# A change to a kernel

A Trainium2 kernel in raw Bass. Each change is traced through the code before it is run; then its result is given, and at the end why.

## The inputs

From the reference program:

~~~python
D_MODEL = 1024
BATCH = 1
SEQ = 256
DEPTH = 2
HEAD_DIM = 64
N_DIFF_HEADS = 4
DIFF_V_DIM = 2 * HEAD_DIM
DIFF_QK = N_DIFF_HEADS * 2 * HEAD_DIM
DIFF_WIDTH = N_DIFF_HEADS * DIFF_V_DIM
N_FOX_HEADS = 8
FOX_WIDTH = N_FOX_HEADS * HEAD_DIM
N_BUCKETS = 32
MAX_DISTANCE = 128
Q_BLOCK = 128
N_KEYS = 128
N_EXPERTS = N_KEYS * N_KEYS
PEER_HEADS = 8
PEER_TOPK = 16
PEER_QDIM = 256
PEER_HALF = PEER_QDIM // 2
TOKEN_BLOCK = 128
EPS = 1e-6
IN_SIZES = (DIFF_QK, DIFF_QK, DIFF_WIDTH, FOX_WIDTH, FOX_WIDTH, FOX_WIDTH, N_FOX_HEADS, D_MODEL, D_MODEL)
IN_WIDTH = sum(IN_SIZES)
N_META = 16
BLOCK = 128
MLA_HEADS = 4
Q_LORA = 256
KV_LORA = 256
QK_NOPE = 128
QK_ROPE = 64
QK_HEAD = QK_NOPE + QK_ROPE
V_HEAD = 128
MLA_WIDTH = MLA_HEADS * V_HEAD
RET_HEADS = 4
RET_HEAD = 128
RET_WIDTH = RET_HEADS * RET_HEAD
MIX_WIDTH = MLA_WIDTH + RET_WIDTH
IN_SIZES_2 = (Q_LORA, KV_LORA, QK_ROPE, RET_WIDTH, RET_WIDTH, RET_WIDTH, RET_WIDTH)
N_IN = sum(IN_SIZES_2)
ROPE_BASE = 10000.0
def setup_inputs(seed=0):
    out = dict(first_inputs(seed))
    for name, value in second_inputs(seed + 1).items():
        if name != "x":
            out[name + "_2"] = value
    return out
def setup_inputs(seed=0):
    import zlib
    import numpy as np
    out = dict(_drawn_inputs(seed))
    spreads = {}
    factors = {'norm2_g': 4.837,
     'q_a_norm_g_2': 6.656,
     'kv_a_norm_g_2': 2.85,
     'q_norm_g_2': 6.089,
     'k_norm_g_2': 6.881,
     'mla_out_norm_g_2': 3.222,
     'ret_norm_g_2': 5.749,
     'ret_norm_b_2': 5.63,
     'ffn_norm_g_2': 3.385}
    for name, (base, spread) in spreads.items():
        noise = np.random.default_rng([zlib.crc32(name.encode()), seed]).standard_normal(out[name].shape)
        drawn = base * np.exp(spread * noise) if base else spread * noise
        out[name] = __import__('jax').numpy.asarray(drawn.astype(out[name].dtype))
    for name, factor in factors.items():
        out[name] = (out[name] * factor).astype(out[name].dtype)
    return out
~~~

## The kernel

This version passes the check below. Parts that the changes do not touch are left out, as marked.

~~~python
import math
from contextlib import ExitStack
import numpy as np
import concourse.bass as bass
from concourse import mybir
ALU = mybir.AluOpType
ACT = mybir.ActivationFunctionType
AX = mybir.AxisListType
F32 = mybir.dt.float32
U32 = mybir.dt.uint32
P = 128
D = 1024
KC = D // P
SEQ = 256
META = 16
T2 = SEQ + META
DEPTH = 2
# ... lines 18 to 31 left out
MH = 4
RH = 4
# ... lines 34 to 53 left out
K2_D, K2_CR, K2_SR, K2_CM, K2_SM, K2_MASK = 0, 1088, 1360, 1632, 1904, 2176
# ... lines 55 to 80 left out
GROUPS_TILE = PAIRS * GROUPS
# ... lines 82 to 106 left out
        + [17, 18, 19, 20, 21, 22, 23, 24] + [25, 26, 28, 30])
STEPS_A = len(SLOT)
UNIT = {2 * h + 1: h for h in range(DH)} | {2 * DH + h: DH + h for h in range(FH)}
# ... lines 110 to 122 stand in the diff
UNITS2 = [(t, l) for t in range(2) for l in range(DEPTH)]
FREED2 = {"fbc": ("b_f", KC), "kpe": ("b_kp", 1), "bc2": ("b_bc", 1), "rqA": ("b_rot", 1), "rqB": ("b_rot", 2),
          "rkA": ("b_rot", 3), "rkB": ("b_rot", 4),
          "rv": ("b_rv", 1), "rvm": ("b_rv", 2), "rgA": ("b_rg", 1), "rgB": ("b_rg", 2), "mbA": ("b_y", 2), "mbB": ("b_y", 4),
          "rbA": ("b_ty", 2), "rbB": ("b_ty", 4)}
FREED2.update({f"out{c}": ("b_x", i + 1) for i, c in enumerate("ABCD")})
FREED2.update({f"dn{c}": ("b_x", c + 5) for c in range(KC)})
FREED2.update({f"g{j}": ("b_g", j + 1) for j in range(1, FC // 2)})
FREED2.update({f"u{j}": ("b_act", j + 1) for j in range(1, FC // 2)})
FREED2.update({"g0": ("b_raw", 1), "u0": ("b_raw", 2)})
EVACS2 = {(t, l): [n for n in groups2(t, l) if n not in FREED2] for t, l in UNITS2}
S_USES = {0: ["meta", "m0", "m1", "m2", "m3", "r0", "r1", "r2", "r3"], 1: ["m0", "m1", "m2", "m3", "r0", "r1", "r2", "r3"]}
O_USES = ["m0", "m1", "r0", "m2", "r1", "m3", "r2", "r3"]
TURNS2 = {0: ["meta", "m0", "m1", "m2", "m3"], 1: ["m0", "m1", "m2", "m3"]}
# ... lines 137 to 147 stand in the diff
EARLY = (4,)
def group_order():
    units = [[(v, n) for n in groups2(t, l)] for v, (t, l) in enumerate(UNITS2)]
    early, units[2] = units[2][:len(EARLY)], units[2][len(EARLY):]
    for n, k in zip(early, EARLY):
        at = units[1].index((1, f"dn{k}"))
# ... lines 154 to 162 left out
def wide(k):
    return min(P, 512 // k)
# ... lines 165 to 174 left out
    out, done, at = [], 0, 0.0
# ... lines 176 to 188 left out
def program(nc, x_in, meta_in, ws, c1_in, c2_in, fin_g, rel, k1_in, k2_in, euv, out):
    with ExitStack() as ctx:
        def sem(name):
            return ctx.enter_context(nc.semaphore(name))
        def bank(name):
            return ctx.enter_context(nc.psum_tensor(name, [P, 512], F32))
        def tensors(stack):
            def sb(name, shape, dt=F32):
                return stack.enter_context(nc.sbuf_tensor(name, shape, dt))
            return sb
        def part(buf, at, *shape):
            n = math.prod(shape)
            v = buf[:, at:at + n]
            names = "abc"[:len(shape)]
            if len(shape) == 1:
                return v
            return v.rearrange(f"p ({' '.join(names)}) -> p {' '.join(names)}",
                               **{k: s for k, s in zip(names, shape)})
        used = {}
# ... lines 208 to 210 left out
            def sb(n, shape, dt=F32):
                used[name] += math.prod(shape[1:])
                return base(n, shape, dt)
            return sb
        sb = tensors(ctx)
# ... lines 216 to 219 left out
        ones = sb("ones", [P, 1])
# ... lines 221 to 253 left out
            more = sb("more", [P, MORE, 2 * D])
            w3 = more[:, :, :].rearrange("p a n -> p (a n)")
        sb = region(ctx, "second")
# ... lines 257 to 263 stand in the diff
        hB = sb("hB", [P, KC, T0])
        stb = sb("stb", [P, 176])
        gq = sb("gq", [P, 2])
        rgb = sb("rgb", [P, 8])
        with ExitStack() as ffn:
            sf = tensors(ffn)
            actT = sf("actT", [P, FC, T0])
            gt = sf("gt", [P, 2, 2, T0])
        cq = sb("cq", [P, 4, T0])
# ... lines 273 to 279 stand in the diff
        bcs = sb("bcs", [P, T0])
        soft0, turned0 = soft[:, 0:6 * T0], soft[:, 6 * T0:]
        sqx = xr = part(soft, 0, KC, T0)
        gs = part(soft, KC * T0, 2, T0)
# ... lines 284 to 296 stand in the diff
            row = sb("row", [P, ROWS, 2 * D])
            diag = sb("diag", [P, 2 * DIAG_SLOTS, P])
            acc = sb("acc", [P, D])
            h2n = sb("h2n", [P, 2, D])
            sil0, rot0 = part(h2n[:, 0, :], 0, RH, T0), part(h2n[:, 0, :], RH * T0, 2, T0)
            sq2_0 = part(h2n[:, 0, :], 0, KC, P)
# ... lines 303 to 311 left out
            gvec = row[0:DH, 1, 0:384]
            toeplitz = part(row[:, 2, :], 0, DH, 256)
# ... lines 314 to 320 stand in the diff
            late_rows = sb("late_rows", [P, KC * P])
            sil1, rot1, sq2_1 = part(late_rows, 0, RH, P), part(late_rows, RH * P, 2, P), part(late_rows, 0, KC, P)
# ... lines 323 to 328 left out
        S = [bank("s0"), bank("s1")]
# ... lines 330 to 332 left out
        B = {n: sem(n) for n in PER_UNIT}
# ... lines 334 to 346 left out
        def window_order(lead, attend, experts, layer2):
# ... lines 348 to 363 left out
            for k in range((1 - lead) * TURN):
                next(e)
                yield
            units = [layer2(v) for v in range(2 * DEPTH)]
            for k in last_order():
                next(e if k == "rows" else units[k])
# ... lines 370 to 375 stand in the diff
            def __init__(self, u):
                self.u, self.l, self.tt = u, u // 2, u % 2
            def at(self, name, k):
                return self.u * PER_TILE[name] + k
            def wait(self, eng, name, k):
                eng.wait_ge(A[name], self.at(name, k))
            def inc(self, ins, name):
                ins.then_inc(A[name], 1)
            def filled(self, eng, group):
                self.wait(eng, "a_pj", GA[group] + 1)
            def evacuated(self, eng, group):
                sem_, k = FREED[group]
                self.wait(eng, sem_, k)
            def bank(self, group):
                return PA[(self.u * NG + GA[group]) % 2]
        class Unit:
# ... lines 392 to 404 left out
            def wait(self, eng, name, k):
                eng.wait_ge(B[name], self.at(name, k))
            def inc(self, ins, name):
                ins.then_inc(B[name], 1)
                self.made[name] = self.made.get(name, 0) + 1
            def q(self, group):
                return PLACE2[self.v, group]
            def filled(self, eng, group):
                eng.wait_ge(A["a_pj"], UNITS * NG + self.q(group) + 1)
            def evacuated(self, eng, group):
                sem_, k = self.freed[group]
                self.wait(eng, sem_, k)
            def bank(self, group):
                return (PA + EA)[self.q(group) % RING2]
            def squared(self, eng, name):
                self.wait(eng, "b_sq", squares2(self.l).index(name) + 1)
            def rooted(self, eng, name):
                self.wait(eng, "b_r", roots2(self.l).index(name) + 1)
            def s_use(self, name):
                return S_USES[self.t].index(name)
            def check(self, names):
                for n in names:
                    if self.made.get(n, 0) != per_unit(n, self.t, self.l):
                        print("COUNT", self.v, n, self.made.get(n, 0), "declared", per_unit(n, self.t, self.l))
                        assert False, n
# ... lines 430 to 445 left out
        def _(sp):
            sp.dma_start(xT[:, :, META:T2], x_in).then_inc(x_full, 16)
            sp.dma_start(cols[:, 0:NC1], c1_in[0, :, :]).then_inc(a_cols, 16)
            for n in range(UNITS * TILES1):
# ... lines 450 to 454 left out
                if n == 8:
                    sp.dma_start(xT[:, :, 0:META], meta_in).then_inc(meta_full, 16)
                    sp.dma_start(fing[:], fin_g).then_inc(meta_full, 16)
            for n in range(2 * DEPTH * TILES2):
# ... lines 459 to 470 left out
                sp.dma_start(w[:, 0:c], ws[DEPTH * TILES1 + n // TILES2 % DEPTH * TILES2 + i, :, 0:c]).then_inc(full, 16)
            for t in range(2):
                for k in range(0, KC, KC // 2):
                    sp.wait_ge(B["b_x"], Unit(2 * t + 1).at("b_x", 4 + k + KC // 2))
# ... lines 475 to 477 left out
        def _(pe):
            def attend(u):
# ... lines 480 to 508 left out
                def features(name, w, c0, act, kcs, arriving=None):
                    b = group(name)
                    for c in range(4):
                        for k in range(kcs):
                            if c == 0 and arriving and k in arriving[1]:
                                T.wait(pe, arriving[0], arriving[1][k])
                            m = pe.matmul(b[:, c * P:(c + 1) * P], w[:, k, (c0 + c) * P:(c0 + c + 1) * P], act[:, k, :],
                                          start=k == 0, stop=k == kcs - 1)
                    T.inc(m, "a_pj")
# ... lines 518 to 687 left out
            def layer2(v):
                U = Unit(v)
                t, l, T, main = U.t, U.l, U.T, U.main
                kn, kr, rk = (kn1, kr1, rk1) if t else (kn0[l], kr0[l], rk0[l])
# ... lines 692 to 708 left out
                def rows(x, k, r=slice(0, P)):
                    return [x[r, k, main]] + ([] if t else [x[r, k, 0:P]])
# ... lines 711 to 735 left out
                def features(name, w, cs, act, kcs, m=P, arriving=None):
                    b = group(name)
                    for i, c in enumerate(cs):
                        for k in range(kcs):
                            if i == 0 and arriving and k in arriving[1]:
                                U.wait(pe, arriving[0], arriving[1][k])
                            x = pe.matmul(b[0:m, i * T:(i + 1) * T], w[:, k, c:c + m], act[:, k, 0:T], start=k == 0,
                                          stop=k == kcs - 1)
                    done(x)
# ... lines 745 to 759 left out
                def pt_free(name):
                    i = TURNS2[t].index(name)
                    if v or i:
                        U.wait(pe, "b_pt", i)
                def meta_scores():
                    if t:
                        return
                    b = s_bank("meta")
# ... lines 768 to 774 stand in the diff
                        return
                    U.wait(pe, "b_mp", 1)
                    pt_free("meta")
                    for h in range(MH):
                        m = pe.transpose(PT[0:META, h * META:(h + 1) * META], msoft[:, 2, h * META:(h + 1) * META],
                                         ident[0:META, 0:META])
# ... lines 781 to 791 stand in the diff
                    U.wait(pe, "b_p", h + 1)
                    pt_free(f"m{h}")
                    for i, c in enumerate((0, META, T0)[:2 + t]):
                        m = pe.transpose(PT[:, i * P:(i + 1) * P], pr[:, h % 2, c:c + P], ident)
                    U.inc(m, "b_t")
                def values(h):
                    U.wait(pe, "b_pt", TURNS2[t].index(f"m{h}") + 1)
# ... lines 799 to 807 left out
                def ret_scores(h):
                    if h == 0:
                        U.wait(pe, "b_rr", 4)
# ... lines 811 to 818 left out
                def ret_sums(h):
                    if h == 0:
                        U.wait(pe, "b_rv", per_unit("b_rv", t, l))
# ... lines 822 to 831 left out
                def head_sums(name, parts, n):
                    b = group(name)
                    at = 0
                    for s in range(U.c):
                        for h in range(4):
                            for i, (x, sq_) in enumerate(parts):
                                if s == 0 and h == 0 and sq_:
                                    U.squared(pe, sq_)
                                w = min(P, 512 - at * n)
                                m = pe.matmul(b[:, at * n:at * n + w], rows(x, h, slice(0, x.shape[0]))[s],
                                              ones[0:x.shape[0], :].to_broadcast([x.shape[0], w]), start=i == 0,
                                              stop=i == len(parts) - 1)
                            at += 1
# ... lines 845 to 858 stand in the diff
                        pe.matmul(b[:, at * n:at * n + c], rows(sqk, h)[s], ones[:].to_broadcast([P, c]), start=True, stop=True)
                    for s in range(U.c):
                        at = 8 * U.c + s
# ... lines 862 to 877 stand in the diff
                    U.squared(pe, "knB")
                    for s in range(U.c):
                        pe.matmul(b[:, at * n:(at + 1) * n], sqp[:, main if s == 0 else slice(0, P)], ones[0:64, :].to_broadcast([64, n]), start=True, stop=True)
# ... lines 881 to 908 left out
                wq = w[:, 0, 0:1536].rearrange("p (k n) -> p k n", k=2)
# ... lines 910 to 912 left out
                features("qnB", wq, (2 * P, 3 * P), cq, 2)
                yield
                b = group("sa")
                U.squared(pe, "cqB")
                for g in range(2):
                    for s in range(U.c):
                        for k in range(2):
                            at = g * U.c + s
# ... lines 921 to 928 stand in the diff
                yield
                tokens("v", wkv, 512, cq[:, 2:4, :], 2, main, P)
                if not t:
                    tokens("vm", wkv, 512, cq[:, 2:4, :], 2, slice(0, META), META)
                w = weights(2, KC)
                ra, sb_ = group("rqA"), group("sqk")
                q_sums, k_sums = query_sums(sb_), key_sums(sb_)
                for i, c in enumerate((0, P)):
# ... lines 937 to 943 stand in the diff
                    joint_sums(sb_)
                rb_ = group("rqB")
                for i, c in enumerate((2 * P, 3 * P)):
                    for k in range(KC):
                        x = pe.matmul(rb_[:, i * T:(i + 1) * T], w[:, k, c:c + P], hB[:, k, 0:T], start=k == 0, stop=k == KC - 1)
                        if i == 0 and t:
                            next(k_sums, None)
# ... lines 951 to 964 left out
                U.wait(pe, "b_kr", 2)
                U.wait(pe, "b_kn", 2)
                U.wait(pe, "b_qr", 1)
# ... lines 968 to 1013 left out
                halves = (group("outA"), group("outB")) if t else ()
                for i, b in enumerate(halves):
                    for k in range(MH):
                        if i == 0:
                            U.wait(pe, "b_y", k + 1)
# ... lines 1019 to 1022 left out
                for i, b in enumerate(halves):
                    for k in range(MH, KC):
                        if i == 0:
                            U.wait(pe, "b_y", k + 1)
# ... lines 1027 to 1048 left out
                for j in range(1, FC // 2):
                    w = weights(8 + j, KC)
                    features(f"g{j}", w, (0, P), hB, KC, P, ("b_h", {k: KC + k + 1 for k in range(KC)}) if j == 1 else None)
                    features(f"u{j}", w, (2 * P, 3 * P), hB, KC)
                    yield
                for c in range(KC):
                    w = weights(8 + FC // 2 + c, FC, FC * P)
                    first = ("b_act", {k: k // 2 + 1 for k in range(FC)}) if c == 0 else None
                    features(f"dn{c}", w, (0,), actT, FC, P, first)
                    yield
                U.check(["b_s", "b_t", "b_o", "b_ks"])
            pe.wait_ge(memset_done, 1)
            for _ in range(4):
                pe.matmul(EA[1][:], ones[:].to_broadcast([P, P]), ones[:].to_broadcast([P, 512]), start=True, stop=True)
            for _ in window_order(0, attend, experts, layer2):
                pass
        @block.scalar
        def _(act):
            def attend(u):
# ... lines 1068 to 1071 left out
                def out(name, dst, scale=1.0):
                    T.filled(act, name)
                    src = T.bank(name)[:]
                    if len(dst.shape) == 3:
                        src = src.rearrange("p (a n) -> p a n", a=dst.shape[1])
                    T.inc(act.activation(dst, src, ACT.Copy, scale=scale), "a_evac")
                def square(hf):
                    T.inc(act.activation(sqA[:, 4 * hf:4 * hf + 4, :], xT[:, 4 * hf:4 * hf + 4, tx], ACT.Square), "a_sq")
# ... lines 1080 to 1193 left out
                if u == UNITS - 1:
                    act.dma_start(cols2[:, 0:NC2], c2_in[0, :, :]).then_inc(b_cols, 16)
                    act.dma_start(k2st[:], k2_in).then_inc(const2_full, 16)
# ... lines 1197 to 1213 left out
            def layer2(v):
                U = Unit(v)
                t, l, T, c, main = U.t, U.l, U.T, U.c, U.main
# ... lines 1217 to 1221 left out
                two = lambda b, m=P: b[0:m, 0:2 * T].rearrange("p (a n) -> p a n", a=2)
                def square(dst, src):
                    U.inc(act.activation(dst, src, ACT.Square), "b_sq")
                def copy(name, dst, src, scale=1.0):
                    U.inc(act.activation(dst, src, ACT.Copy, scale=scale), "b_evac")
                def deviation(name, k, first=False):
                    U.filled(act, name)
                    b = U.bank(name)
                    if first:
                        U.inc(act.activation(stb[:, 16:17], b[:, k * P:k * P + 1], ACT.Identity, scale=EPS / D, bias=eps[:, 3:4]), "b_m")
                        U.wait(act, "b_m", 1)
# ... lines 1233 to 1244 left out
                def turned(h):
                    U.wait(act, "b_t", TURNS2[t].index(f"m{h}") + 1)
                    if h >= 2:
                        U.wait(act, "b_o", O_USES.index(f"m{h - 2}") + 1)
                    k = (2 + t) * P
                    U.inc(act.activation(pt[:, h % 2, 0:k], PT[:, 0:k], ACT.Copy), "b_pt")
                def outputs(name):
                    i = O_USES.index(name)
                    U.wait(act, "b_o", i + 1)
                    at = int(name[1]) + (RH if name[0] == "r" else 0)
                    U.inc(act.activation(yT[:, at, 0:T], O[:, 0:T], ACT.Copy), "b_or")
                def silu_gate(p):
                    name = f"rg{'AB'[p]}"
                    U.wait(act, "b_rg", p + 1)
# ... lines 1259 to 1265 left out
                for i in range(4):
                    if l:
                        Unit(v - 1).wait(act, "b_x", 4 + 2 * i + 2)
# ... lines 1269 to 1291 left out
                U.wait(act, "b_gq", 1)
                for p in range(2):
                    name = f"qn{'AB'[p]}"
                    U.filled(act, name)
                    square(sqq[:, 2 * p:2 * p + 2, 0:T], two(U.bank(name)))
                    copy(name, qn[:, 2 * p:2 * p + 2, 0:T], two(U.bank(name)), scale=gq[:, 0:1])
                yield
                U.filled(act, "sa")
                b = U.bank("sa")
                U.rooted(act, "n1")
                for s in range(c):
# ... lines 1303 to 1313 stand in the diff
                    U.filled(act, name)
                    square(sqk[:, 2 * p:2 * p + 2, 0:T], two(U.bank(name)))
                    copy(name, kn[:, 2 * p:2 * p + 2, 0:T], two(U.bank(name)))
# ... lines 1317 to 1319 left out
                copy("v", v1[:] if t else v0[l][:], U.bank("v")[:], scale=stb[:, 20:21])
# ... lines 1321 to 1340 left out
                if not t:
                    U.wait(act, "b_t", 1)
# ... lines 1343 to 1363 left out
                U.wait(act, "b_or", O_USES.index("m3") + 1)
# ... lines 1365 to 1381 left out
                for i in range(4):
                    U.wait(act, "b_x", i + 1)
# ... lines 1384 to 1391 left out
                U.wait(act, "b_raw", 1)
                U.inc(act.activation(gt[:, 0, :, 0:T], gs[:, :, 0:T], ACT.Tanh, scale=0.5), "b_gt")
                yield
                for j in range(1, FC // 2):
# ... lines 1396 to 1399 left out
                    if j == 1 and v < 2 * DEPTH - 1:
                        U.wait(act, "b_h", 2 * KC)
# ... lines 1402 to 1414 left out
        def _(dve):
# ... lines 1416 to 1585 left out
            rows = lambda x, n: [x[:, i, :] for i in range(n)]
# ... lines 1587 to 1610 left out
            def best_experts(k, h0=0, h1=2):
# ... lines 1612 to 1628 left out
                dve.tensor_scalar(idx[:, k % 2, chosen], idxf[:, chosen], 0.0, None, ALU.add).then_inc(e_idx, 1)
# ... lines 1630 to 1638 left out
            def expert_sum(u):
                dve.wait_ge(v_free, pe_rows((u + 1) * GROUPS_TILE) + u + 1)
                for hf in range(2):
                    x = xT[:, 4 * hf:4 * hf + 4, tokens_of(u % 2)]
                    total = (S if u == UNITS - 1 else EA)[hf]
                    tt_(x, x, total[:].rearrange("p (c t) -> p c t", c=4), ALU.add).then_inc(e_x, 1)
# ... lines 1645 to 1657 left out
            def experts():
                for q in range(TURNS_E * GROUPS):
# ... lines 1660 to 1663 left out
                    first = q % GROUPS_TILE == 0
# ... lines 1665 to 1667 left out
                    for i in range(GB):
# ... lines 1669 to 1671 left out
                        dve.tensor_tensor_reduce(out=r, in0=r, in1=h2n[:, u % 2, :],
                                                 scale=1.0, scalar=0.0, op0=ALU.mult, op1=ALU.add,
# ... lines 1674 to 1708 left out
            def layer2(v):
                U = Unit(v)
                t, l, T, c, main = U.t, U.l, U.T, U.c, U.main
                kn, kr, rk = (kn1, kr1, rk1) if t else (kn0[l], kr0[l], rk0[l])
# ... lines 1713 to 1716 left out
                two = lambda b, m=P: b[0:m, 0:2 * T].rearrange("p (a n) -> p a n", a=2)
                each = lambda x, k: x.unsqueeze(1).to_broadcast([x.shape[0], k, T])
                def bstep(ins):
                    ins.then_inc(b_step, 1)
                    settled["b"] += 1
# ... lines 1722 to 1739 left out
                def gained(W, i):
                    W.inc(dve.tensor_scalar(hB[:, i, 0:T], xT[:, i, U.x], col(C2_N1 + i), None, ALU.mult), "b_h")
                def rotate(name, dst, p, k):
                    U.filled(dve, name)
                    b, tmp = two(U.bank(name)), (rot1 if t else rot0)[:, 0:2, 0:T]
                    U.wait(dve, "b_rr" if k > 1 else "b_qr", max(k - 1, 1))
                    tt_(tmp[64:128], b[0:64], each(sinR[0:64, U.x], 2), ALU.mult)
                    tt_(tmp[0:64], b[64:128], each(sinR[64:128, U.x], 2), ALU.mult)
                    d = dst[:, 2 * p:2 * p + 2, 0:T]
# ... lines 1749 to 1762 stand in the diff
                    bstep(dve.tensor_reduce(stb[0:m, 130:134], b, AX.X, ALU.add))
                    bsettle()
                    square = stb[0:m, 170 + k - 1:171 + k - 1]
                    bstep(dve.tensor_scalar(stb[0:m, 134:138], stb[0:m, 130:134], square, -1.0 / P, ALU.mult, ALU.mult))
                    bsettle()
                    U.inc(stt(dst.rearrange("p (h e) -> p h e", h=RH), b, square,
                              stb[0:m, 134:138].unsqueeze(2).to_broadcast([m, RH, P]), ALU.mult, ALU.add), "b_rv")
                def s_read(name):
                    i = U.s_use(name)
                    U.wait(dve, "b_s", i + 1)
# ... lines 1773 to 1782 left out
                def probs(h):
# ... lines 1784 to 1786 left out
                    if h >= 2:
                        U.wait(dve, "b_t", TURNS2[t].index(f"m{h - 2}") + 1)
                    bsettle()
                    U.inc(dve.tensor_scalar(pr[:, p, 0:n], ex[:, p, 0:n], stb[:, 128 + p:129 + p], None, ALU.mult), "b_p")
                def decayed(h):
                    b = s_read(f"r{h}")
                    if h >= 2:
                        U.wait(dve, "b_o", O_USES.index(f"r{h - 2}") + 1)
# ... lines 1795 to 1803 left out
                wide = lambda x: x.unsqueeze(2).to_broadcast([META, MH, META])
# ... lines 1805 to 1826 left out
                def gate_scaled(p):
                    name = f"rg{'AB'[p]}"
                    U.filled(dve, name)
                    U.wait(dve, "b_rr", 4)
                    U.inc(tt_((rot1 if t else rot0)[:, :, 0:T], two(U.bank(name)), each(bcs[:, 0:T], 2), ALU.mult), "b_rg")
                def gated(p):
                    U.wait(dve, "b_rt", p + 1)
# ... lines 1834 to 1851 left out
                        U.inc(dve.tensor_scalar(hB[:, i, main], xT[:, i, U.xmain], stb[:, 144 + i:145 + i], None, ALU.mult), "b_h")
                root("st1", c + (l == 0))
                U.wait(dve, "b_r", 1)
# ... lines 1855 to 1857 left out
                U.inc(dve.tensor_scalar(gq[:], cols2[:, C2_QG:C2_QG + 2], QKH ** -0.5, None, ALU.mult), "b_gq")
                yield
                if l == 0:
                    U.filled(dve, "fbc")
                    for i in range(KC):
                        U.inc(stt(xT[:, i, U.xmain], xT[:, i, U.xmain], fing[:, i:i + 1], U.bank("fbc")[:, 0:P], ALU.mult, ALU.mult),
                              "b_f")
                U.squared(dve, "kpe")
                U.evacuated(dve, "bc1")
                U.inc(stt(kpg[:, 0:T], U.bank("kpe")[0:64, 0:T], cols2[0:64, C2_KG + 1:C2_KG + 2], bcs[0:64, 0:T], ALU.mult, ALU.mult),
                      "b_kp")
                yield
# ... lines 1870 to 1884 stand in the diff
                U.evacuated(dve, "sqk")
                bstep(dve.reciprocal(stb[:, 32:32 + 4 * c], stb[:, 24:24 + 4 * c]))
                bsettle()
                dve.tensor_scalar(stb[:, 40:40 + 4 * c], stb[:, 32:32 + 4 * c], -1.0, None, ALU.mult)
                bstep(tt_(stb[:, 48 + 4 * c:48 + 5 * c], stb[:, 48 + 4 * c:48 + 5 * c], stb[:, 170:170 + c], ALU.mult))
# ... lines 1890 to 1894 left out
                U.inc(m, "b_r")
                U.wait(dve, "b_sk", 1)
                bstep(dve.reciprocal(stb[:, 74:74 + 4 * c], stb[:, 66:66 + 4 * c]))
# ... lines 1898 to 1900 left out
                U.inc(m, "b_r")
                rotate("rqB", rq, 1, 2)
# ... lines 1903 to 1909 stand in the diff
                    U.inc(stt(x, x, col(C2_KG), two((PT, O)[p]), ALU.mult, ALU.mult), "b_kn")
                rotate("rkA", rk, 0, 3)
# ... lines 1912 to 1952 left out
                for h in range(RH):
# ... lines 1954 to 1957 left out
                    U.wait(dve, "b_ty", h + 1)
                    U.inc(stt(x, x, rgb[:, 4 + h:5 + h], sil[:, h, 0:T], ALU.add, ALU.mult), "b_y")
                yield
                for i in range(4):
# ... lines 1962 to 1965 left out
                    U.wait(dve, "b_x", i + 1)
                    for k in (2 * i, 2 * i + 1):
                        U.inc(dve.tensor_scalar(xr[:, k, 0:T], xT[:, k, U.x], col(C2_N2 + k), None, ALU.mult), "b_xr")
# ... lines 1969 to 1973 left out
                U.wait(dve, "b_bc", 1)
# ... lines 1975 to 1978 left out
                for j in range(FC // 2):
                    g = gt[:, j % 2, :, 0:T]
                    U.wait(dve, "b_gt", j + 1)
                    if j == 0:
                        U.wait(dve, "b_raw", 1)
                        U.inc(stt(g, g, 1.0, gs[:, :, 0:T], ALU.add, ALU.mult), "b_g")
                        U.filled(dve, "u0")
                        U.wait(dve, "b_g", 1)
                        U.inc(tt_(gs[:, :, 0:T], two(U.bank("u0")), scaled, ALU.mult), "b_raw")
                        U.wait(dve, "b_raw", 2)
                        up = gs[:, :, 0:T]
                    else:
                        U.filled(dve, f"g{j}")
                        U.inc(stt(g, g, 1.0, two(U.bank(f"g{j}")), ALU.add, ALU.mult), "b_g")
                        U.wait(dve, "b_g", j + 1)
# ... lines 1994 to 1997 left out
                for i in range(KC):
                    U.filled(dve, f"dn{i}")
                    x = xT[:, i, U.x]
                    U.inc(stt(x, U.bank(f"dn{i}")[:, 0:T], 0.5, x, ALU.mult, ALU.add), "b_x")
                    if l == 0 and i:
                        if i == 1:
                            dve.wait_ge(b_cols, 16 * (v + 2))
                        U.wait(dve, "b_x", 4 + i)
                        gained(Unit(v + 1), i - 1)
                        if i == KC - 1:
# ... lines 2008 to 2014 stand in the diff
            dve.memset(eps[:, 3:4], EPS * EPS)
            dve.memset(eps[:, 0:1], EPS)
# ... lines 2017 to 2054 left out
def column(v, rows=P):
    return v.reshape(-1, rows).T
def layout_stream(a):
    tiles = []
# ... lines 2059 to 2076 left out
        tiles.append(padded(np.concatenate([chunks(q, 768), chunks(kv, 1024)], axis=2)))
# ... lines 2078 to 2081 left out
    return np.concatenate(tiles, axis=0)
# ... lines 2083 to 2097 left out
def layout_cols2(a):
    out = np.zeros((DEPTH, P, NC2), np.float32)
    for l in range(DEPTH):
        o = out[l]
        for at, name in ((C2_N1, "attn_norm_g_2"), (C2_N2, "ffn_norm_g_2"), (C2_QA, "q_a_norm_g_2"),
                         (C2_KVA, "kv_a_norm_g_2"), (C2_MO, "mla_out_norm_g_2"), (C2_RG, "ret_norm_g_2"),
                         (C2_RB, "ret_norm_b_2")):
            c = column(a[name][l])
# ... lines 2106 to 2112 stand in the diff
    k = np.zeros((P, NK1), np.float32)
    p = np.arange(P)
    k[:, K_ID:K_ID + P] = np.eye(P)
    k[:, K_FLIP:K_FLIP + P] = np.eye(P)[::-1]
    causal = np.where(p[:, None] >= p[None, :], 0.0, NEG)
    k[:, K_MASK + P:K_MASK + 2 * P] = causal
    k[:, K_IOTA:K_IOTA + CAND] = np.arange(CAND)
    y = np.arange(384)
# ... lines 2121 to 2127 left out
def constants2():
    k = np.zeros((P, NK2), np.float32)
    p = np.arange(P)
    for h in range(RH):
        lg = math.log(1.0 - 2.0 ** (-5.0 - h))
        diff = np.arange(T2)[None, :] - p[:, None]
        k[:, K2_D + T2 * h:K2_D + T2 * (h + 1)] = np.where(diff >= 0, np.exp(np.maximum(diff, 0) * lg), 0.0) * P ** -0.5
    pos = np.arange(T2, dtype=np.float32)
# ... lines 2136 to 2143 stand in the diff
    import concourse.bacc as bacc
    from concourse.bass_utils import run_bass_kernel_spmd
    a = {k: np.asarray(v) for k, v in inputs.items()}
    feed = {
        "x": a["x"][0].T.reshape(KC, P, SEQ).transpose(1, 0, 2),
        "meta": a["meta_tokens_2"].T.reshape(KC, P, META).transpose(1, 0, 2),
# ... lines 2150 to 2169 left out
~~~

## The check

Each version is built for the chip and then run in the instruction-level simulator with its race detector on. The run must end, and the outputs must be finite and agree with the reference within bounds. A version can fail by a data race, a semaphore race, a deadlock, NaN or inf, wrong values, a read of memory that it has not written, or a refusal by the build. The simulator fills memory that was never written with NaN and refuses most reads of bytes that still belong to an earlier tile. The race detector takes semaphore waits and drains, with what follows from them, as order. Queue order serves between TensorE's matmuls and transposes, except in the row-tile case below; on another engine it does not order a compute instruction's write after an earlier compute instruction's read, whatever the distance. It also counts as data races, when nothing orders them, two engines on one PSUM bank and 32-partition quadrant, reads included; two matmuls from different row tiles of one tiling mode into one bank and quadrant; and two Pool instructions in which different Q7 cores both read or both write the same 16 partitions, the cores being counted from each operand's start partition. A wait on an engine's compute instruction covers its earlier compute instructions. Most reads of SBUF or PSUM bytes last written under another tensor's name are refused, padding included.

## Change 1, to the kernel above

~~~diff
--- before.py
+++ after.py
@@ -110,13 +110,13 @@
 T0 = META + P
 LATE = 4
 def groups2(t, l):
-    return (["st1", "cqA", "cqB", "bc1"] + (["fbc"] if l == 0 else []) + ["kpe", "qnA", "qnB", "sa", "qrA", "qrB", "knA", "knB", "v"]
+    return (["st1", "cqA", "cqB", "bc1"] + (["fbc"] if l == 0 else []) + ["kpe", "qnA", "qnB", "sa", "qr", "knA", "knB", "v"]
             + (["vm"] if t == 0 else []) + ["rqA", "sqk", "rqB", "rkA", "rkB", "rv"]
             + (["rvm"] if t == 0 else []) + ["rgA", "rgB", "sm", "mbA", "mbB", "sr", "rbA", "rbB"]
             + [f"out{c}" for c in "ABCD"] + ["g0", "st2", "u0", "bc2"] + [f"{x}{j}" for j in range(1, FC // 2) for x in "gu"]
             + [f"dn{c}" for c in range(KC)])
 def squares2(l):
-    return ([f"n{i}" for i in range(4)] + ([f"f{i}" for i in range(4)] if l == 0 else []) + ["cqA", "cqB", "kpe", "qnA", "qnB", "qrA", "qrB", "knA", "knB"]
+    return ([f"n{i}" for i in range(4)] + ([f"f{i}" for i in range(4)] if l == 0 else []) + ["cqA", "cqB", "kpe", "qnA", "qnB", "qr", "knA", "knB"]
             + ["mo", "ro"] + [f"m{i}" for i in range(4)])
 def roots2(l):
     return ["n1", "kv", "q", "k", "m", "r", "n2"]
@@ -137,11 +137,11 @@
 def per_unit(name, t, l):
     first, meta = int(l == 0), int(t == 0)
     return {"b_evac": len(EVACS2[t, l]), "b_sq": len(squares2(l)), "b_r": len(roots2(l)), "b_sk": 1, "b_ks": 4, "b_gq": 1, "b_f": KC * first, "b_m": first, "b_bc": 1, "b_kp": 1, "b_xr": KC, "b_raw": 2,
-            "b_h": 2 * KC, "b_rot": 4, "b_rr": 4, "b_kr": 2, "b_kn": 2, "b_qr": 1, "b_rv": 1 + meta, "b_rt": 2, "b_rg": 2, "b_ty": RH,
+            "b_h": 2 * KC, "b_rot": 4, "b_rr": 4, "b_kr": 2, "b_fold": 1 - meta, "b_kn": 2, "b_qr": 1, "b_rv": 1 + meta, "b_rt": 2, "b_rg": 2, "b_ty": RH,
             "b_y": 8, "b_x": 4 + KC, "b_gt": FC // 2, "b_g": FC // 2, "b_act": FC // 2, "b_s": len(S_USES[t]), "b_sr": len(S_USES[t]),
             "b_l": MH, "b_e": MH, "b_p": MH, "b_ml": meta, "b_me": meta, "b_mp": meta, "b_t": len(TURNS2[t]),
             "b_pt": len(TURNS2[t]), "b_o": 8, "b_or": 8}[name]
-PER_UNIT = ["b_evac", "b_sq", "b_r", "b_sk", "b_ks", "b_gq", "b_f", "b_m", "b_bc", "b_kp", "b_xr", "b_raw", "b_h", "b_rot", "b_rr", "b_kr", "b_kn", "b_qr", "b_rv", "b_rt", "b_rg",
+PER_UNIT = ["b_evac", "b_sq", "b_r", "b_sk", "b_ks", "b_gq", "b_f", "b_m", "b_bc", "b_kp", "b_xr", "b_raw", "b_h", "b_rot", "b_rr", "b_kr", "b_fold", "b_kn", "b_qr", "b_rv", "b_rt", "b_rg",
             "b_ty", "b_y", "b_x", "b_gt", "b_g", "b_act", "b_s", "b_sr", "b_l", "b_e", "b_p", "b_ml", "b_me", "b_mp", "b_t", "b_pt",
             "b_o", "b_or"]
 BASE = {n: [sum(per_unit(n, t, l) for t, l in UNITS2[:v]) for v in range(len(UNITS2) + 1)] for n in PER_UNIT}
@@ -257,7 +257,7 @@
         cols2 = sb("cols2", [P, NC2])
         k2st = sb("k2st", [P, NK2])
         kn0 = [sb(f"kn0_{l}", [P, MH, T0]) for l in range(DEPTH)]
-        kr0 = [sb(f"kr0_{l}", [64, MH, T0]) for l in range(DEPTH)]
+        kr0 = [sb(f"kr0_{l}", [P, MH // 2, T0]) for l in range(DEPTH)]
         rk0 = [sb(f"rk0_{l}", [P, RH, T0]) for l in range(DEPTH)]
         v0, rv0 = ([sb(f"{n}0_{l}", [P, 512]) for l in range(DEPTH)] for n in ("v", "rv"))
         vm, rvm = ([sb(f"{n}m_{l}", [META, 512]) for l in range(DEPTH)] for n in ("v", "rv"))
@@ -273,7 +273,7 @@
         sqo = cq
         kpg, kro, sqp = sb("kpg", [64, T0]), sb("kro", [64, T0]), sb("sqp", [64, T0])
         rq = sb("rq", [P, RH, T0])
-        qn, qr = sb("qn", [P, MH, T0]), sb("qr", [64, MH, T0])
+        qn, qr = sb("qn", [P, MH, T0]), sb("qr", [P, MH // 2, T0])
         yT = sb("yT", [P, KC, T0])
         sqc, sqq, sqk, sqm = rq, yT[:, 0:4, :], yT[:, 4:8, :], qn
         soft = sb("soft", [P, 6 * T0 + 4 * P + 2 * T0 + 2 * P])
@@ -284,13 +284,13 @@
         nl0, ex0, pr0 = (part(soft0, 2 * T0 * i, 2, T0) for i in range(3))
         rot = soft0[:, 0:4 * T0].rearrange("p (h t) -> p h t", h=4)
         pt0, rp0 = part(turned0, 0, 2, 2 * P), part(turned0, 4 * P, 2, T0 + P)
-        sqr = part(turned0, 0, 4, T0)
+        sqr = part(turned0, 0, MH // 2, T0)
         msoft = sb("msoft", [META, 3, MH * META])
         mcol = sb("mcol", [META, 4, MH])
         if used["first"] > used["second"]:
-            sb("spare", [P, used["first"] - used["second"]])
+            sb("spare", [P, used["first"] - used["second"] + 64])
         cosR, sinR = (k2st[:, c:c + T2] for c in (K2_CR, K2_SR))
-        cosM, sinM = (k2st[0:64, c:c + T2] for c in (K2_CM, K2_SM))
+        cosM, sinM = (k2st[:, c:c + T2] for c in (K2_CM, K2_SM))
         mask2 = k2st[:, K2_MASK:K2_MASK + T2]
         with ExitStack() as gather_stage:
             sb = tensors(gather_stage)
@@ -314,7 +314,7 @@
         with ExitStack() as late:
             sb = tensors(late)
             wlate = sb("wlate", [P, LATE, TILE])
-            kn1, kr1 = sb("kn1", [P, MH, P]), sb("kr1", [64, MH, P])
+            kn1, kr1 = sb("kn1", [P, MH, P]), sb("kr1", [P, MH // 2, P])
             rk1 = sb("rk1", [P, RH, P])
             v1, rv1 = sb("v1", [P, 512]), sb("rv1", [P, 512])
             nl1, ex1, pr1 = (sb(n, [P, 2, T2]) for n in ("nl1", "ex1", "pr1"))
@@ -370,6 +370,8 @@
                 yield
             for x in [e] + units:
                 next(x, None)
+        def half(h):
+            return slice(64 * (h % 2), 64 * (h % 2) + 64)
         def tokens_of(tt):
             return slice(META + tt * P, META + (tt + 1) * P)
         class Tile:
@@ -768,7 +770,7 @@
                     for h in range(MH):
                         o = b[0:META, h * META:(h + 1) * META]
                         pe.matmul(o, qn[:, h, 0:META], kn[:, h, 0:META], start=True, stop=False)
-                        m = pe.matmul(o, qr[:, h, 0:META], kr[:, h, 0:META], start=False, stop=True)
+                        m = pe.matmul(o, qr[half(h), h // 2, 0:META], kr[half(h), h // 2, 0:META], start=False, stop=True)
                     U.inc(m, "b_s")
                 def meta_turn():
                     if t:
@@ -781,11 +783,11 @@
                     U.inc(m, "b_t")
                 def scores(h):
                     b = s_bank(f"m{h}")
-                    q, r = qn[:, h, main], qr[:, h, main]
+                    q, r = qn[:, h, main], qr[half(h), h // 2, main]
                     pe.matmul(b[:, 0:T0], q, kn0[l][:, h, 0:T0], start=True, stop=False)
-                    m = pe.matmul(b[:, 0:T0], r, kr0[l][:, h, 0:T0], start=False, stop=True)
+                    m = pe.matmul(b[:, 0:T0], r, kr0[l][half(h), h // 2, 0:T0], start=False, stop=True)
                     if t:
-                        pe.matmul(b[:, T0:T2], r, kr1[:, h, 0:P], start=True, stop=False)
+                        pe.matmul(b[:, T0:T2], r, kr1[half(h), h // 2, 0:P], start=True, stop=False)
                         m = pe.matmul(b[:, T0:T2], q, kn1[:, h, 0:P], start=False, stop=True)
                     U.inc(m, "b_s")
                 def turn(h):
@@ -845,14 +847,14 @@
                     return b, at, m
                 def joint_sums(b):
                     n = wide(9 * U.c)
-                    U.squared(pe, "qrB")
+                    U.squared(pe, "qr")
                     U.squared(pe, "knB")
                     cols_ = lambda at: min(P, 512 - at * n)
                     for at in range(4 * U.c):
                         s, h = divmod(at, 4)
                         c = cols_(at)
                         pe.matmul(b[:, at * n:at * n + c], rows(sqq, h)[s], ones[:].to_broadcast([P, c]), start=True, stop=False)
-                        pe.matmul(b[:, at * n:(at + 1) * n], rows(sqr, h, slice(0, 64))[s], ones[0:64, :].to_broadcast([64, n]), start=False, stop=True)
+                        pe.matmul(b[:, at * n:(at + 1) * n], rows(sqr, h // 2, half(h))[s], ones[half(h), :].to_broadcast([64, n]), start=False, stop=True)
                     for at in range(4 * U.c, 8 * U.c):
                         s, h = divmod(at - 4 * U.c, 4)
                         c = cols_(at)
@@ -862,16 +864,11 @@
                         m = pe.matmul(b[:, at * n:(at + 1) * n], sqp[:, main if s == 0 else slice(0, P)], ones[0:64, :].to_broadcast([64, n]), start=True, stop=True)
                     done(m)
                 def query_sums(b):
-                    n = wide(9 * U.c)
-                    at = 0
-                    U.squared(pe, "qrB")
-                    for s in range(U.c):
-                        for h in range(4):
-                            pe.matmul(b[:, at * n:(at + 1) * n], rows(sqq, h)[s], ones[:].to_broadcast([P, n]), start=True, stop=False)
-                            yield
-                            pe.matmul(b[:, at * n:(at + 1) * n], rows(sqr, h, slice(0, 64))[s], ones[0:64, :].to_broadcast([64, n]), start=False, stop=True)
-                            yield
-                            at += 1
+                    n = wide(9)
+                    U.wait(pe, "b_fold", 1)
+                    for h in range(4):
+                        pe.matmul(b[:, h * n:(h + 1) * n], sqq[:, h, main], ones[:].to_broadcast([P, n]), start=True, stop=True)
+                        yield
                 def key_sums(b):
                     n = wide(9 * U.c)
                     at = 8 * U.c
@@ -921,8 +918,7 @@
                             m = pe.matmul(b[:, at * P:(at + 1) * P], rows(sqc, 2 * g + k)[s], ones[:].to_broadcast([P, P]),
                                           start=k == 0, stop=k == 1)
                 done(m)
-                features("qrA", wq, (512, 576), cq, 2, 64)
-                features("qrB", wq, (640, 704), cq, 2, 64)
+                features("qr", wq, (512, 640), cq, 2)
                 yield
                 features("knA", wkv, (0, P), cq[:, 2:4, :], 2)
                 features("knB", wkv, (2 * P, 3 * P), cq[:, 2:4, :], 2)
@@ -937,7 +933,7 @@
                     for k in range(KC):
                         x = pe.matmul(ra[:, i * T:(i + 1) * T], w[:, k, c:c + P], hB[:, k, 0:T], start=k == 0, stop=k == KC - 1)
                         if i and t:
-                            next(q_sums)
+                            next(q_sums, None)
                 done(x)
                 yield
                 if not t:
@@ -1303,11 +1299,9 @@
                     act.activation(stb[:, 18 + s:19 + s], b[:, (c + s) * P:(c + s) * P + 1], ACT.Sqrt, scale=1.0 / 256, bias=stb[:, 172 + s:173 + s])
                     m = act.activation(stb[:, 16 + s:17 + s], b[:, s * P:s * P + 1], ACT.Identity, scale=EPS / 256, bias=stb[:, 174 + s:175 + s])
                 U.inc(m, "b_evac")
-                for p in range(2):
-                    name = f"qr{'AB'[p]}"
-                    U.filled(act, name)
-                    square(sqr[0:64, 2 * p:2 * p + 2, 0:T], two(U.bank(name), 64))
-                    copy(name, qr[:, 2 * p:2 * p + 2, 0:T], two(U.bank(name), 64), scale=gq[0:64, 1:2])
+                U.filled(act, "qr")
+                square(sqr[:, :, 0:T], two(U.bank("qr")))
+                copy("qr", qr[:, :, 0:T], two(U.bank("qr")), scale=gq[:, 1:2])
                 yield
                 for p in range(2):
                     name = f"kn{'AB'[p]}"
@@ -1749,14 +1743,22 @@
                     U.inc(tt_(d, b, each(cosR[:, U.x], 2), ALU.mult), "b_rot")
                     U.wait(dve, "b_rot", k)
                     U.inc(tt_(d, d, tmp, ALU.add), "b_rr")
-                def turn64(dst, src, k):
-                    tmp = rot[0:64, 0:k, 0:T]
-                    tt_(tmp[32:64], src[0:32], each(sinM[0:32, U.x], k), ALU.mult)
-                    bstep(tt_(tmp[0:32], src[32:64], each(sinM[32:64, U.x], k), ALU.mult))
+                def turn64(dst, src, k, halves):
+                    n = 64 * halves
+                    tmp = rot[0:n, 0:k, 0:T]
+                    for b in range(0, n, 64):
+                        tt_(tmp[b + 32:b + 64], src[b:b + 32], each(sinM[b:b + 32, U.x], k), ALU.mult)
+                        m = tt_(tmp[b:b + 32], src[b + 32:b + 64], each(sinM[b + 32:b + 64, U.x], k), ALU.mult)
+                    bstep(m)
                     bsettle()
-                    bstep(tt_(dst, src, each(cosM[:, U.x], k), ALU.mult))
+                    bstep(tt_(dst, src, each(cosM[0:n, U.x], k), ALU.mult))
                     bsettle()
                     return tt_(dst, dst, tmp, ALU.add)
+                def fold():
+                    U.wait(dve, "b_sq", squares2(l).index("qr") + 1)
+                    x = sqq[:, :, 0:T].rearrange("p (a b) n -> p a b n", b=2)
+                    tt_(x[0:64, :, 0, :], x[0:64, :, 0, :], sqr[0:64, :, 0:T], ALU.add)
+                    U.inc(tt_(x[64:128, :, 1, :], x[64:128, :, 1, :], sqr[64:128, :, 0:T], ALU.add), "b_fold")
                 def centered(name, dst, m, k):
                     U.filled(dve, name)
                     b = U.bank(name)[0:m, :].rearrange("p (h e) -> p h e", h=RH)
@@ -1870,15 +1872,17 @@
                 if v == 0:
                     dve.wait_ge(const2_full, 16)
                 U.wait(dve, "b_kp", 1)
-                bstep(turn64(kro[:, 0:T].unsqueeze(1), kpg[:, 0:T].unsqueeze(1), 1))
+                bstep(turn64(kro[:, 0:T].unsqueeze(1), kpg[:, 0:T].unsqueeze(1), 1, 1))
                 yield
                 U.evacuated(dve, "sa")
                 bstep(dve.reciprocal(stb[:, 20:20 + c], stb[:, 18:18 + c]))
                 bsettle()
                 U.inc(tt_(stb[:, 22:22 + c], stb[:, 20:20 + c], stb[:, 20:20 + c], ALU.mult), "b_r")
                 yield
-                U.evacuated(dve, "qrB")
-                U.inc(turn64(qr[:, :, 0:T], qr[:, :, 0:T], MH), "b_qr")
+                U.evacuated(dve, "qr")
+                if t:
+                    fold()
+                U.inc(turn64(qr[:, :, 0:T], qr[:, :, 0:T], MH // 2, 2), "b_qr")
                 yield
                 rotate("rqA", rq, 0, 1)
                 yield
@@ -1903,7 +1907,8 @@
                 yield
                 for p in range(2):
                     U.wait(dve, "b_ks", p + 1)
-                    U.inc(tt_(kr[:, 2 * p:2 * p + 2, 0:T], each(kro[:, 0:T], 2), two(S[p], 64), ALU.mult), "b_kr")
+                    tt_(kr[0:64, p, 0:T], kro[:, 0:T], S[p][0:64, 0:T], ALU.mult)
+                    U.inc(tt_(kr[64:128, p, 0:T], kro[:, 0:T], S[p][0:64, T:2 * T], ALU.mult), "b_kr")
                 for p in range(2):
                     U.wait(dve, "b_ks", p + 3)
                     x = kn[:, 2 * p:2 * p + 2, 0:T]
@@ -2008,7 +2013,7 @@
                             U.wait(dve, "b_x", 4 + KC)
                             gained(Unit(v + 1), i)
                     yield
-                U.check(["b_r", "b_gq", "b_f", "b_kp", "b_xr", "b_raw", "b_rot", "b_rr", "b_kr", "b_kn", "b_qr", "b_rv", "b_rg", "b_ty", "b_y", "b_x", "b_g",
+                U.check(["b_r", "b_gq", "b_f", "b_kp", "b_xr", "b_raw", "b_rot", "b_rr", "b_kr", "b_fold", "b_kn", "b_qr", "b_rv", "b_rg", "b_ty", "b_y", "b_x", "b_g",
                          "b_act", "b_sr", "b_l", "b_p", "b_ml", "b_mp"])
             dve.memset(ones[:], 1.0)
             dve.memset(eps[:, 2:3], 0.0)
@@ -2106,7 +2111,7 @@
             o[:, at:at + c.shape[1]] = c
         for at, name in ((C2_QG, "q_norm_g_2"), (C2_KG, "k_norm_g_2")):
             o[:, at] = a[name][l][:P]
-            o[:64, at + 1] = a[name][l][P:]
+            o[:, at + 1] = np.tile(a[name][l][P:], 2)
         o[:, C2_KPE:] = a["w_in_2"][l][:, 512:576].reshape(KC, P, 64).transpose(1, 0, 2).reshape(P, KC * 64)
     return out
 def constants1():
@@ -2136,8 +2141,8 @@
     for dim, c, s in ((128, K2_CR, K2_SR), (64, K2_CM, K2_SM)):
         inv = (np.float32(10000.0) ** (-np.arange(0, dim, 2, dtype=np.float32) / dim)).astype(np.float32)
         ang = (pos[None, :] * inv[:, None]).astype(np.float32)
-        k[:dim, c:c + T2] = np.concatenate([np.cos(ang), np.cos(ang)])
-        k[:dim, s:s + T2] = np.concatenate([np.sin(ang), -np.sin(ang)])
+        k[:, c:c + T2] = np.tile(np.cos(ang), (2 * P // dim, 1))
+        k[:, s:s + T2] = np.tile(np.concatenate([np.sin(ang), -np.sin(ang)]), (P // dim, 1))
     k[:, K2_MASK:K2_MASK + T2] = np.where((T0 + p)[:, None] >= np.arange(T2)[None, :], 0.0, NEG)
     return k
 def kernel(**inputs):
~~~

### Trace

**Step 1. Hunks in order.**
- `groups2`, `squares2`: `qrA`,`qrB` become one `qr`, so there is one PSUM group and one square fewer per unit.
- `per_unit`, `PER_UNIT`: new semaphore `b_fold`, 0 for t=0 and 1 for t=1.
- `kr0`, `qr`, `kr1`: from 64 partitions x 4 slots to 128 x 2.
- `sqr`: 2 slots, all partitions. `spare` gains 64 words. `cosM`,`sinM` cover 128 rows.
- `half(h)`: partition slice 0:64 or 64:128.
- PE `meta_scores`, `scores`: rope operands at `half(h)`, slot `h // 2`.
- PE `joint_sums`: `sqr` rows and `ones` at `half(h)`. `query_sums`: four matmuls after `b_fold`.
- PE features `qr`: two 128-wide chunks. `next(q_sums, None)`.
- ACT: one square and one copy for `qr`.
- DVE: `turn64` with `halves`, new `fold`, `kr` written in two halves, check list.
- Host: gain column tiled, cos and sin tiled.

**Step 2. Head placement.** `features("qr", wq, (512, 640), cq, 2)` has m=128. Chunk 0 covers columns 512..639: old head 0 (512) on partitions 0..63 and head 1 (576) on 64..127. Chunk 1 starts at 640: heads 2 and 3 (704). Its end, 768, equals n = 1536/2. Head h is therefore at `half(h)`, slot `h // 2`, as the readers take it. The output is 2*144 = 288 columns at most, within one bank.

**Step 3. Group ring and counts.** `qr` is not in `FREED2`, so `EVACS2` holds it after `sa`. ACT increments `b_evac` for `sa`, then once for `qr`, then the kn copies: the same order. The square list has `qr` between `qnB` and `knA`, and ACT squares in that order. PE requests sa, qr, knA, knB, v, as the list does. Could the shortened ring deadlock? `RING2` is left out. If it were 4, `v` would wait for `sa`, which ACT evacuates before `qr`. That needs `sa` filled and root `n1`, the latter made earlier by DVE. Nothing printed closes a cycle.

**Step 4. Gains and tables.** `scale=gq[:, 1:2]` now reads rows 64..127. `gq[:]` is computed from `cols2[:, C2_QG:C2_QG + 2]` on all rows, and the host fills 128 rows by `np.tile(..., 2)`. For dim 64, `ang` has 32 rows; cos is tiled 4 times and sin (64 rows) twice, giving 128 each. For dim 128, cos is 64 x 2 and sin 128 x 1. These are the old values.

**Step 5. `turn64`.** With halves=2, b=0 writes tmp 32:64 and 0:32; b=64 writes 96:128 and 64:96. Each pair of SBUF inputs starts on one quadrant (0, 32, 64, 96), so the two-quadrant hang in the Trainium skill's VectorE page does not arise. `bstep(m)` sits on the last of the four, covering the earlier ones. `bsettle()` precedes the in-place cosine product, and another precedes the add. For `kro`, n=64 reproduces the old form.
New bytes: `rot` partitions 64..127, slots 0 and 1, which lie under `sqx`. Do PE reads of `sqx` still run? They belong to st1, ahead of `qr` on PE, and DVE has waited for `qr` evacuated. The earlier `kro` add that read tmp is stepped, then settled after the `sa` reciprocal. Closed.

**Step 6. `sqr`.** It occupies `soft` words 6*T0..8*T0, formerly up to 10*T0. Rows 64..127 are newly written by `square(sqr[:, :, 0:T], ...)`, after `filled(act, "qr")`, hence after the PE statistics reads. `fold` reads exactly 0:T. All read bytes are written under the name `soft`.

**Step 7. `fold`, t=1.** It waits for the `qr` square, which covers qnA and qnB on ACT. `x[0:64, :, 0, :]` is heads 0 and 2 and takes `sqr[0:64]`; `x[64:128, :, 1, :]` is heads 1 and 3. Adding 64 rope squares into 64 of the 128 nope rows gives the same column sum. The second add carries `b_fold`, which covers the first. PE waits `b_fold` for 1 before reading `sqq[:, h, main]`. For t=1, n = wide(9) = min(128, 56) = 56, so heads write 0, 56, 112, 168: the old columns.
Generator: eight `next(q_sums, None)` calls at i=1; the first four issue all matmuls, the fifth ends it. No StopIteration. DVE reaches `fold` after waiting only for earlier groups, so PE and DVE do not wait on each other. Check: made 0 for t=0, 1 for t=1.

**Step 8. Later writes over what `fold` touched.** The next writers of this part of `soft`, such as `xr`, follow waits on PE results issued after PE's own wait on `b_fold`. The DVE read is ordered through that chain. `yT` is rewritten after `b_o`, likewise later than the sums.

**Step 9. `kr`.** `kr[64:128, p]` takes `kro` (rows 0..63) and `S[p][0:64, T:2 * T]`, one SBUF and one PSUM input, output at 64. Head 2p is at columns 0:T and 2p+1 at T:2T, as `two(S[p], 64)` had it. `b_kr` on the second covers the first. Two increments, as declared.

**Step 10. Row tiles.** For t=0, `joint_sums` puts into one bank: K=128 head 0, K=64 at row 0, K=128 head 1, K=64 at row 64, and so on. Do the two K=64 matmuls count as different row tiles of one mode in one bank and quadrant? They do by shape. Between them stands a K=128 matmul, which uses all rows and therefore shares rows with each neighbour. The exception covers row tiles of one tiling mode, and the full array is another mode, so queue order runs through it: row 0, full, row 64. `meta_scores` has the same alternation. After head 3, full key sums precede `sqp` at row 0. In `scores` for t=1 the two adjacent K=64 matmuls use the same `half(h)`. `query_sums` no longer has any K=64 matmul. Whether the detector follows order through the full matmul is the residual doubt; the Trainium skill does not say how a mode change is treated.

**Step 11. Operands of Step 10.** Both operands start at partition 64 for odd h, including `ones[half(h), :]`, which has 128 rows. In the pairs of `joint_sums` and `meta_scores` start and stop flags are unchanged: the full matmul starts, the K=64 one accumulates.

**Step 12. Space.** The second region loses 2*288 + 288 = 864 words. `spare` then adds the difference to the first plus 64 words (256 bytes). The total cannot be formed from printed lines. `kr1` shrinks as well.

**Step 13. Weighing.** Indices, counts, sums and waits agree. The riskiest new access is the row-64 matmul in `joint_sums` beside the row-0 one in the same bank; the intervening `rows(sqq, h)[s]` matmul over all 128 rows closes it. A race report there is the main alternative, with a layout refusal far behind. The forecast is a pass.

Verdict before the run: it passes the check (chance of passing: 69 in 100).

### Result

The version failed with a data race.

~~~text
PsumBankConflict: PSUM bank conflict (core 0): PE WRITE(ea1) and the earlier PE WRITE(ea1) both use PSUM bank 3, partitions 0-31, and nothing orders them: the earlier instruction is PE instruction #4856 and engine PE is only synchronized with PE instructions through #4834. PSUM collision: two Tensor Engine matmuls from different row tiles (stationary operands at SBUF partitions 0 and 64, tiling mode 64x128) write the same PSUM bank quadrant (partitions 0-127 and 0-127) without ordering. The PE array runs different row tiles of one tiling mode concurrently; on trn2 this is NRT error 1004 (PSUM_COLLISION) at 4 or more fp32 columns per matmul and silently wrong sums at 1-2 columns.
Prior Instruction I-6428 :  PE Matmult out=[dt.float32@ea1_set:[[512, 128], [1, 28]]] in=[dt.float32@ones_set:[[1, 64], [0, 28]], dt.float32@soft_set+880:[[1920, 64], [1, 128]]] start_tensor_calc=False stop_tensor_calc=True tile_size=(64, 128) tile_position=(0, 0) 
Current Instruction I-6430 :  PE Matmult out=[dt.float32@ea1_set+28:[[512, 128], [1, 28]]] in=[dt.float32@ones_set+64:[[1, 64], [0, 28]], dt.float32@soft_set+123760:[[1920, 64], [1, 128]]] start_tensor_calc=False stop_tensor_calc=True tile_size=(64, 128) tile_position=(64, 0) 
~~~

## Trying a fix

The prior I-6428 is the K=64 matmul of head 0 in `joint_sums`: `ones` from partition 0, ea1 columns 0 to 27. The current I-6430 is head 1's, from partition 64, columns 28 to 55 (n = 512 // 18 = 28). Bank 3 holds both; PE is synchronized only through #4834, before #4856. Step 10 let the full matmul between them count as order; it does not. The `sqr` line at `half(h)` set this off. The later `sqp` matmul at row 0 meets the same row-64 writes, and `meta_scores` repeats the alternation in one bank. The repair can remove row 64 from the sums or order it. `fold` already removes it for t=1, so it serves t=0 too. `meta_scores` needs a completion wait between its even and odd heads.

~~~diff
--- before.py
+++ after.py
@@ -138,11 +138,11 @@
     first, meta = int(l == 0), int(t == 0)
     return {"b_evac": len(EVACS2[t, l]), "b_sq": len(squares2(l)), "b_r": len(roots2(l)), "b_sk": 1, "b_ks": 4, "b_gq": 1, "b_f": KC * first, "b_m": first, "b_bc": 1, "b_kp": 1, "b_xr": KC, "b_raw": 2,
-            "b_h": 2 * KC, "b_rot": 4, "b_rr": 4, "b_kr": 2, "b_fold": 1 - meta, "b_kn": 2, "b_qr": 1, "b_rv": 1 + meta, "b_rt": 2, "b_rg": 2, "b_ty": RH,
+            "b_h": 2 * KC, "b_rot": 4, "b_rr": 4, "b_kr": 2, "b_fold": 1, "b_kn": 2, "b_qr": 1, "b_rv": 1 + meta, "b_rt": 2, "b_rg": 2, "b_ty": RH,
             "b_y": 8, "b_x": 4 + KC, "b_gt": FC // 2, "b_g": FC // 2, "b_act": FC // 2, "b_s": len(S_USES[t]), "b_sr": len(S_USES[t]),
             "b_l": MH, "b_e": MH, "b_p": MH, "b_ml": meta, "b_me": meta, "b_mp": meta, "b_t": len(TURNS2[t]),
-            "b_pt": len(TURNS2[t]), "b_o": 8, "b_or": 8}[name]
+            "b_pt": len(TURNS2[t]), "b_o": 8, "b_or": 8, "b_mh": meta}[name]
 PER_UNIT = ["b_evac", "b_sq", "b_r", "b_sk", "b_ks", "b_gq", "b_f", "b_m", "b_bc", "b_kp", "b_xr", "b_raw", "b_h", "b_rot", "b_rr", "b_kr", "b_fold", "b_kn", "b_qr", "b_rv", "b_rt", "b_rg",
             "b_ty", "b_y", "b_x", "b_gt", "b_g", "b_act", "b_s", "b_sr", "b_l", "b_e", "b_p", "b_ml", "b_me", "b_mp", "b_t", "b_pt",
-            "b_o", "b_or"]
+            "b_o", "b_or", "b_mh"]
 BASE = {n: [sum(per_unit(n, t, l) for t, l in UNITS2[:v]) for v in range(len(UNITS2) + 1)] for n in PER_UNIT}
 EARLY = (4,)
@@ -768,5 +768,8 @@
                         return
                     b = s_bank("meta")
-                    for h in range(MH):
+                    for h in (0, 2, 1, 3):
+                        if h == 1:
+                            U.inc(m, "b_mh")
+                            U.wait(pe, "b_mh", 1)
                         o = b[0:META, h * META:(h + 1) * META]
                         pe.matmul(o, qn[:, h, 0:META], kn[:, h, 0:META], start=True, stop=False)
@@ -848,5 +851,5 @@
                 def joint_sums(b):
                     n = wide(9 * U.c)
-                    U.squared(pe, "qr")
+                    U.wait(pe, "b_fold", 1)
                     U.squared(pe, "knB")
                     cols_ = lambda at: min(P, 512 - at * n)
@@ -854,6 +857,5 @@
                         s, h = divmod(at, 4)
                         c = cols_(at)
-                        pe.matmul(b[:, at * n:at * n + c], rows(sqq, h)[s], ones[:].to_broadcast([P, c]), start=True, stop=False)
-                        pe.matmul(b[:, at * n:(at + 1) * n], rows(sqr, h // 2, half(h))[s], ones[half(h), :].to_broadcast([64, n]), start=False, stop=True)
+                        pe.matmul(b[:, at * n:at * n + c], rows(sqq, h)[s], ones[:].to_broadcast([P, c]), start=True, stop=True)
                     for at in range(4 * U.c, 8 * U.c):
                         s, h = divmod(at - 4 * U.c, 4)
@@ -1053,5 +1055,5 @@
                     features(f"dn{c}", w, (0,), actT, FC, P, first)
                     yield
-                U.check(["b_s", "b_t", "b_o", "b_ks"])
+                U.check(["b_s", "b_t", "b_o", "b_ks", "b_mh"])
             pe.wait_ge(memset_done, 1)
             for _ in range(4):
@@ -1881,6 +1883,5 @@
                 yield
                 U.evacuated(dve, "qr")
-                if t:
-                    fold()
+                fold()
                 U.inc(turn64(qr[:, :, 0:T], qr[:, :, 0:T], MH // 2, 2), "b_qr")
                 yield
~~~

With `fold` in every unit, the only K=64 matmuls left in the sums bank are those of `sqp`, all at row 0. In `meta_scores` heads 0 and 2 finish before heads 1 and 3 start, through the new `b_mh`. `b_fold` becomes 1 per unit and `b_mh` equals `meta`, as made. `fold` waits only for earlier groups, so no cycle appears. The remaining risks are a space total and orders in left-out lines, which change 1 may have disturbed and the first fault hid. Chance of passing: 79 in 100.

The patched version passed the check.

The patch leaves no row-64 operand in `joint_sums`, and the check accepts that and the new order of `meta_scores`; it was not run on a chip. The patch cures the fault: the sums keep one row tile, and the meta scores get a completion wait. It gives up the direct `sqr` sums of t=0; the query sums there now wait for `fold` on DVE. No run tested the `meta_scores` hunk alone. The printed lines show no further place to mend.

## Why change 1 failed

The rule that decides stands in the check and in the message: queue order serves between TensorE's matmuls and transposes except across row tiles of one tiling mode in one bank and quadrant, and only a semaphore wait or a drain, or what follows from them, orders those. Before the change the rope operands started at partition 0, so they shared one row tile.

The Trainium skill's PSUM page gives the collision of two row tiles of one tiling mode in one bank and quadrant. Its TensorE page has matmuls start and complete in program order, yet those of different row tiles overlap in time. Whether these two would overlap on a chip, with a full-height matmul between them, is not shown by these runs.

The trace in hindsight. Step 10 went wrong. It found the right pair and closed it with "queue order runs through it: row 0, full, row 64". That was assumed: the check excepts row tiles of one tiling mode from queue order and names semaphore waits and drains as order, not an intervening matmul. Step 10 itself called this "the residual doubt", yet Step 13 said that the `rows(sqq, h)[s]` matmul "closes it".

The printed loop shows no wait between `at` = 0 and `at` = 1, since both `U.squared` calls stand above it. That was enough to leave the suspicion open as a race. The same argument cleared `meta_scores`, and also the pair of head 3 at row 64 and `sqp` at row 0. The patched version orders the first with `b_mh` and has no row-64 operand left in `joint_sums`. No run shows whether the checker would have reported either. Of the deciding steps, Steps 2, 3 and 7 hold.

To carry over. When a change moves 64-row matmul operands to partition 64, list every pair of different row tiles of one tiling mode that write one PSUM bank and quadrant, and require a semaphore wait or a drain, or order that follows from one, between them; do not count a full-height matmul in between as order.
